# A change to a kernel

A Trainium2 kernel in raw Bass. Each change is traced through the code before it is run; then its result is given, and at the end why.

## The inputs

From the reference program:

~~~python
D_MODEL = 1024
BATCH = 1
SEQ = 512
DEPTH = 1
CHUNK = 64
EPS = 1e-6
RWKV_HEAD = 64
RWKV_HEADS = 8
RWKV_WIDTH = RWKV_HEADS * RWKV_HEAD
DECAY_LORA = 64
ICLR_LORA = 64
GATE_LORA = 128
GN_EPS = 64e-5
MLSTM_HEADS = 4
MLSTM_DK = 64
MLSTM_DV = 128
MLSTM_QK = MLSTM_HEADS * MLSTM_DK
MLSTM_WIDTH = MLSTM_HEADS * MLSTM_DV
CONV_WIDTH = 4
GATE_SOFTCAP = 15.0
MIX_WIDTH = RWKV_WIDTH + MLSTM_WIDTH
RWKV_COLS = 3 * RWKV_WIDTH + DECAY_LORA + ICLR_LORA + GATE_LORA
MLSTM_COLS = 2 * MLSTM_QK + 2 * MLSTM_WIDTH + 2 * MLSTM_HEADS
IN_COLS = RWKV_COLS + MLSTM_COLS
N_GROUPS = 4
EXPERTS_PER_GROUP = 8
N_EXPERTS = N_GROUPS * EXPERTS_PER_GROUP
TOP_K = 2
D_EXPERT = 256
D_CONV = D_MODEL
CONV_WIDTH_2 = 31
SSM_EXPAND = 2
D_INNER = SSM_EXPAND * D_MODEL
HEAD_DIM = 64
N_SSM_HEADS = D_INNER // HEAD_DIM
D_STATE = 128
SSM_CONV_WIDTH = 4
D_XBC = D_INNER + 2 * N_GROUPS * D_STATE
D_FF = ((8 * D_MODEL // 3 + 255) // 256) * 256
NORM_EPS = 1e-6
LN_EPS = 1e-5
def setup_inputs(seed=0):
    out = dict(first_inputs(seed))
    for name, value in second_inputs(seed + 1).items():
        if name != "x":
            out[name + "_2"] = value
    return out
def setup_inputs(seed=0):
    import zlib
    import numpy as np
    out = dict(_drawn_inputs(seed))
    spreads = {}
    factors = {'ada_b': 4.462,
     'mix_norm_w': 7.935,
     'rwkv_w_up': 22.04,
     'rwkv_k_k': 200.0,
     'rwkv_k_a': 4.494,
     'rwkv_gn_w': 64.0,
     'rwkv_gn_b': 200.0,
     'mlstm_conv_b': 200.0,
     'mlstm_i_b': 64.0,
     'mlstm_hn_w': 64.0,
     'ffn_norm_w': 31.816,
     'moe_b_group': 64.0,
     'moe_b_router': 64.0,
     'b_ada_mix_2': 5.571,
     'conv_dw_b_2': 8.0,
     'conv_ln_w_2': 3.976,
     'conv_ln_b_2': 35.732,
     'ssm_conv_b_2': 8.0,
     'd_skip_2': 8.0,
     'ssm_norm_w_2': 3.068,
     'b_ada_ffn_2': 4.781,
     'rwkv_w0': 8.0,
     'mlstm_conv_w': 8.0,
     'mlstm_f_b': 8.0}
    for name, (base, spread) in spreads.items():
        noise = np.random.default_rng([zlib.crc32(name.encode()), seed]).standard_normal(out[name].shape)
        drawn = base * np.exp(spread * noise) if base else spread * noise
        out[name] = __import__('jax').numpy.asarray(drawn.astype(out[name].dtype))
    for name, factor in factors.items():
        out[name] = (out[name] * factor).astype(out[name].dtype)
    return out
~~~

## The kernel

This version passes the check below. Parts that the changes do not touch are left out, as marked.

~~~python
from contextlib import ExitStack
import numpy as np
import concourse.bass as bass
from concourse import mybir
ALU = mybir.AluOpType
ACT = mybir.ActivationFunctionType
F32 = mybir.dt.float32
F32R = mybir.dt.float32r
AX = mybir.AxisListType
P = 128
T = 512
D = 1024
# ... lines 13 to 15 left out
RING = 6
# ... lines 17 to 32 left out
CAP_E = 64
NO_SLOT = 2048
NG = 4
EG = 8
# ... lines 37 to 54 left out
CONSTS = [
    ("ident", 128), ("ones", 128), ("head_ones", 128), ("strict64", 64), ("causal64", 64), ("eye64", 64), ("spare", 64),
# ... lines 57 to 71 left out
MOD_LATE = 40
MOD_OUT = 64
MOD_RING = 4
FIRST = 6
SH_M, SC_M, G_M, SH_F, SC_F, G_F = (8 * i for i in range(6))
SH_2, SC_2, G_2, SH_3, SC_3, G_3 = (48 + 8 * i for i in range(6))
GOES_ON = {
# ... lines 79 to 152 left out
    "ln_scaled": ("rate_sums", 4),
    "merge_conv": ("rate_before", 4),
    "merge_ssm": ("bonus", 4),
# ... lines 156 to 162 stand in the diff
    "kept": ("x_moe", 8),
    "norm_weight": ("logits", 1),
    "kept_stored": ("x_half", 8),
# ... lines 166 to 176 left out
    "norm_out2_sum": ("norm_out_sum", 1),
    "norm_out2_std": ("norm_out_std", 1),
    "norm_out2_h": ("group_exp", 1),
# ... lines 180 to 191 stand in the diff
    "picks_ranked": ("r_ready", 16),
    "slots_done": ("ranks_done", 1),
    "group_arg": ("bv", 8),
    "second_arg": ("u", 8),
# ... lines 196 to 219 left out
    "sparse_prod": ("down_done", 0),
    "act_turned": ("combine_turned", 0),
# ... lines 222 to 232 left out
        self.engine, self.semaphore, self.count = engine, semaphore, 0
# ... lines 234 to 238 left out
def two_block_program(nc, x_d, w_d, mod_w_d, c_d, col_d, con_d, sma_d, lora_d, combine_d, h_d, y_d, x_kept_d, out_d):
    with ExitStack() as ctx:
        signals = {}
        def S(name):
            while name in GOES_ON:
                name = GOES_ON[name][0]
            if name not in signals:
                signals[name] = ctx.enter_context(nc.semaphore(name))
            return signals[name]
        def at_count(name, n):
            semaphore = S(name)
            while name in GOES_ON:
                name, before = GOES_ON[name]
                n = n + before
            return semaphore, n
# ... lines 254 to 275 left out
        bank = [ctx.enter_context(nc.psum_tensor(f"bank{b}", [P, T], F32)) for b in range(8)]
        def area(offset, *shape):
            n = int(np.prod(shape))
# ... lines 279 to 287 left out
        def constant(name, i=0, n=P, rows=P):
            return con[0:rows, CON[name] + i * n:CON[name] + i * n + n]
        def row_to_all(row, rows, lo=0):
            i = CON["ident"] + row
            return con[lo:lo + rows, i:i + 1].broadcast_to([rows, P])
# ... lines 293 to 295 left out
        ident, ones, head_ones = constant("ident"), constant("ones"), constant("head_ones")
# ... lines 297 to 300 left out
        LATE_SLOTS = [(0, late[:, 1, :], 128), (1, late[:, 2, :], 256), ("_a", arena[:, 0:D], 0), ("_b", arena[:, D:2 * D], 0)]
        OUT_SLOTS = [(0, late[:, 1, :], 224), (1, late[:, 2, :], 352), ("_out", arena[:, 8192:8192 + D], 0)]
# ... lines 303 to 359 left out
        def x_in(t, lo=0, n=T):
            return r_proj[:, t, PAD + lo:PAD + lo + n]
        at = {}
# ... lines 363 to 369 left out
        def m_rows(row, lo=0, n=T):
# ... lines 371 to 403 left out
        def pe_scores(pe, mm, take, tt):
            tok = slice(tt * P, tt * P + P)
# ... lines 406 to 415 left out
        def pe_values(pe, mm, take, tt):
            tok = slice(tt * P, tt * P + P)
# ... lines 418 to 451 left out
        def act_mlstm_gates(act, steps):
# ... lines 453 to 461 left out
            act.activation(m_rows(f_row), m_rows(f_row), ACT.Ln, bias=column("one", rows=MH)).then_inc(S("forget"), 1)
# ... lines 463 to 466 left out
        def act_v_tok(act):
            for tt in range(TT):
                act.wait_ge(*at_count("v_turned", tt + 1))
                act.activation(v_tok[:, tt, :], bank[at[("v_tok", tt)]][:, :], ACT.Copy).then_inc(S("v_tok"), 1)
# ... lines 471 to 511 left out
        def dve_gate_rows(dve, steps):
# ... lines 513 to 528 left out
            last_b = m_last.rearrange("h (c t) -> h c t", t=1).broadcast_to([MH, TT, P])
            dve.tensor_tensor(by_tile(m_rows(w_row)), by_tile(m_rows(max_row)), carried, ALU.subtract).then_inc(S("m_logs"), 1)
            dve.tensor_tensor(by_tile(m_rows(k_row)), by_tile(m_rows(g_row)), last_b, ALU.subtract).then_inc(S("m_logs"), 1)
            dve.tensor_tensor(m_small[0:MH, 8:8 + TT], m_last, m_small[0:MH, 4:4 + TT], ALU.subtract).then_inc(S("m_logs"), 1)
            dve.tensor_tensor(m_rows(f_row), m_rows(b_row), m_rows(max_row), ALU.subtract).then_inc(S("m_logs"), 1)
# ... lines 534 to 537 left out
        def dve_gate_cols(dve):
# ... lines 539 to 541 left out
            for h in range(MH):
                r = slice(64 * (h % 2), 64 * (h % 2) + 64)
# ... lines 544 to 546 left out
            for h in range(MH):
                dve.wait_ge(*at_count("max_done", h + 1))
                for tt in range(TT):
                    dve.tensor_scalar(decay[:, tt, h * P:h * P + P], bank[at[("max", h)]][:, tt * P:tt * P + P],
                                      m_cols[:, tt * MH + h:tt * MH + h + 1], 0.0, ALU.subtract, ALU.max).then_inc(S("decay_arg"), 1)
# ... lines 552 to 561 left out
            for tt in range(TT):
                dve.wait_ge(*at_count("decay", tt + 1))
                dve.tensor_tensor(decay[:, tt, :].rearrange("p (h t) -> p h t", h=MH), decay[:, tt, :].rearrange("p (h t) -> p h t", h=MH),
                                  constant("causal").rearrange("p (a t) -> p a t", a=1).broadcast_to([P, MH, P]), ALU.mult).then_inc(S("decay_masked"), 1)
# ... lines 566 to 605 left out
        sums = area(23656, RW, T)
# ... lines 607 to 619 left out
        level_t = area(4128, 2 * TT, 256)
        gn_square, gn_rate = area(4128, RW, P), area(4640, RW, P)
        silu_c2 = area(12384, D)
        ab = xT
        ring_words = ring[:, :, :].rearrange("p a b -> p (a b)")
        inv2 = ring_words[:, 0:8 * 512].rearrange("p (q n) -> p q n", q=8)
        prod = ring_words[:, 8 * 512:8 * 768].rearrange("p (q n) -> p q n", q=8)
        r_state = rstd[:, 1, 0:256].rearrange("p (n i) -> p n i", n=RW)
        chunk_p = rstd[:, 0, :].rearrange("p (r c x) -> p r c x", r=4, c=8)[:, :, :, 0:1]
        y_rwkv = area(6192 + 4 * TP, RW, TP)[:, :, PAD:TP]
        kk_square, kk_gain = hT[:, 0:4, :], hT[:, 4:8, :]
        def chains(k):
            first = 4 * (k // 2) + k % 2
# ... lines 633 to 640 stand in the diff
            pe.wait_ge(*at_count("r_lora", 2))
            for n in range(RW):
                out = take(("decay_up", n), ("rate", n + 1))
                mm(out[:, :], lora_up[0:64, n * P:n * P + P], r_proj[0:64, WA_TILE, PAD:TP]).then_inc(S("lora_done"), 1)
# ... lines 645 to 658 left out
            r_f, k_f, v_f = r_proj[:, 0:4, PAD:TP], r_proj[:, 4:8, PAD:TP], r_proj[:, 8:12, PAD:TP]
            def turn(i, src, tt):
                out = take(("r_tok", i, tt), ("r_tok", 4 * i + tt + 1))
# ... lines 662 to 676 stand in the diff
                for w in range(2):
                    for i in range(4):
                        for x, q in enumerate(chains(k)):
                            c = (w + x) % 2
# ... lines 681 to 698 stand in the diff
                def one(x, q, rows, half, c, i):
                    h = q % 2 + 2 * i
                    return mm(out[x][rows, c], ab[rows, q, 256 + i * 64:256 + i * 64 + 64], v_tok_r[rows, q // 2, h * 64:h * 64 + 64])
# ... lines 702 to 729 stand in the diff
            pe.wait_ge(*at_count("unit_done", M_TILES + R_TILES))
            for tt in range(TT):
                pairs("ab", tt, kk)
# ... lines 733 to 747 left out
                    left(1 + (s + 1) // 4, (s + 1) % 4)
                right(1 + s // 4, s % 4)
                beside(s)
# ... lines 751 to 758 stand in the diff
                    last.then_inc(S("u_done"), 1)
            pe.wait_ge(*at_count("r_tok", 2 * TT))
            for two in range(2):
                out = [take(("w_t", two, c), ("w_t", 2 * two + c + 1)) for c in range(2)]
                for a in range(2):
                    for i in range(4):
                        for par in range(2):
                            q, h = 4 * two + 2 * a + par, 2 * i + par
                            for c in range(2):
                                rows = slice(64 * c, 64 * c + 64)
                                last = mm(out[c][64 * par:64 * par + 64, a * 256 + i * 64:a * 256 + i * 64 + 64],
                                          kk_tok[rows, q // 2, h * 64:h * 64 + 64], inv2[rows, q, i * 64:i * 64 + 64])
# ... lines 771 to 773 left out
            def keys_values(c):
                tt, rows = c // 2, slice(64 * (c % 2), 64 * (c % 2) + 64)
# ... lines 776 to 792 left out
            for c in range(2 * TT):
                tt, half = divmod(c, 2)
                rows = slice(64 * half, 64 * half + 64)
                tok = slice(c * C64, c * C64 + C64)
                pe.wait_ge(*at_count("r_state", c + 1))
                out = [take(("ws", c, par), ("sa", 2 * c + par + 1)) for par in range(2)]
                for n in range(RW):
                    for par in range(2):
                        r = slice(64 * par, 64 * par + 64)
                        last = mm(out[par][rows, n * 64:n * 64 + 64], w_t[r, n, tok], r_state[r, n, :])
                last.then_inc(S("ws_done"), 1)
                y = take(("y", c), ("y_raw", c + 1))
                for par in range(2):
                    r = slice(64 * par, 64 * par + 64)
                    for n in range(RW):
                        last = mm(y[r, n * 64:n * 64 + 64], r_state[r, n, :], r_f[r, n, tok], n == 0, False)
# ... lines 809 to 829 left out
                if c >= 2 and half == 0:
                    group_mean(tt - 1)
                if c >= 3 and half == 1:
# ... lines 833 to 840 left out
        def act_rwkv(act, steps, upper_out):
# ... lines 842 to 869 left out
            for n in range(RW):
                act.wait_ge(*at_count("lora_done", 2 * RW + n + 1))
                act.activation(gate_r[:, n, :], bank[at[("g_up", n)]][:, :], ACT.Copy).then_inc(S("gate_r"), 1)
            for n in range(RW):
                act.wait_ge(*at_count("bonus_done", n + 1))
                act.activation(bonus[:, n, :], bank[at[("bonus_sum", n)]][:, :], ACT.Copy).then_inc(S("bonus_out"), 1)
            act.wait_ge(*at_count("r_ready", RW))
            def turned(i, tt):
# ... lines 878 to 888 stand in the diff
            act.activation(silu_c2, silu_c2, ACT.Silu).then_inc(S("silu_c"), 1)
            for k in range(4):
                for x, q in enumerate(chains(k)):
                    act.wait_ge(*at_count("bv_done", 2 * k + x + 1))
                    act.activation(ab[:, q, 256:512], bank[at[("bv", q)]][:, 0:256], ACT.Copy).then_inc(S("bv"), 1)
            product(1, 0)
            for s in range(20):
# ... lines 896 to 901 left out
                if s >= 8:
                    turned((s - 8) // 4 + 1, s % 4)
            for k in range(4):
                act.wait_ge(*at_count("mod_used", MOD_OUT))
                for x, q in enumerate(chains(k)):
                    act.wait_ge(*at_count("u_done", 2 * k + x + 1))
                    act.activation(u_tok[:, q // 2, :].rearrange("p (n two d) -> p n two d", n=4, two=2)[:, :, q % 2, :],
                                   four(bank[at[("u", q)]][:, 0:256]), ACT.Copy).then_inc(S("u"), 1)
            for two in range(2):
                for c in range(2):
                    act.wait_ge(*at_count("w_done", 2 * two + c + 1))
                    into = w_t[:, :, two * 256:two * 256 + 256].rearrange("p n (a c t) -> p n a c t", a=2, c=2)[:, :, :, c, :]
                    act.activation(into, bank[at[("w_t", two, c)]][:, :].rearrange("p (a n t) -> p n a t", a=2, n=4), ACT.Copy).then_inc(S("w_t"), 1)
# ... lines 915 to 927 left out
            def upper(tt):
                act.wait_ge(*(at_count("y_rwkv", tt + 1) if tt < TT - 1 else at_count("y_last", 1)))
                act.activation(y_hi_r[:, 0:RW, tt * P:tt * P + P], y_rwkv[:, :, tt * P:tt * P + P], ACT.Copy).then_inc(S("y_hi"), 1)
            act.preload_act_table_set(LN_EXP)
            for n in range(MH):
                act.activation(y_hi_r[:, RW + n, :], y_mlstm[:, n, :], ACT.Copy).then_inc(S("y_hi"), 1)
            for c in range(2 * TT):
                act.wait_ge(*at_count("y_in_done", c + 1))
                act.activation(y_rwkv[:, :, c * C64:c * C64 + C64], four(bank[at[("y", c)]][:, 0:256]), ACT.Copy).then_inc(S("y_raw"), 1)
# ... lines 937 to 954 left out
        def dve_shift(dve, t):
# ... lines 956 to 960 left out
            dve.tensor_tensor(shift_diff, x_in(t, -1), x_in(t), ALU.subtract).then_inc(S("shift_diff"), 1)
            dve.wait_ge(*at_count("shift_diff", t + 1))
            dve.scalar_tensor_tensor(x_in(t), shift_diff, column("rwkv_mu", t), x_in(t), ALU.mult, ALU.add).then_inc(S("shifted"), 1)
        def dve_rwkv(dve, steps, modulate, mod_bias, half_add):
# ... lines 965 to 968 left out
            for n in range(RW):
                dve.wait_ge(*at_count("rate", n + 1))
                dve.tensor_tensor_scan(sums[:, n, :], constant("reset64", 0, T), rate[:, n, :], 0.0, ALU.mult, ALU.add).then_inc(S("rate_sums"), 1)
            dve.wait_ge(*at_count("rate_sums", RW))
            for n in range(RW):
                dve.tensor_tensor(rate[:, n, :], sums[:, n, :], rate[:, n, :], ALU.subtract).then_inc(S("rate_before"), 1)
# ... lines 975 to 993 left out
            for i, (x, f) in enumerate(((kk, rate), (b_in, cum_inv), (r_proj[:, 4:8, PAD:TP], cum_inv))):
# ... lines 995 to 1004 left out
            def masked(kind, q, into, mask):
                out = bank[at[(kind, q)]][:, :].rearrange("p (i h t) -> p i h t", i=2, h=4)
                m = constant(mask, 0, 64).rearrange("p (a t) -> p a t", a=1).broadcast_to([P, 4, 64])
                dve.wait_ge(*at_count("pairs_done", (0 if kind == "ab" else 8) + q + 1))
                if kind == "ab":
                    m = constant(mask, 0, 64).rearrange("p (a t) -> p a t", a=1).broadcast_to([P, 8, 64])
                    dve.tensor_tensor(into[0].rearrange("p (h t) -> p h t", h=8), bank[at[(kind, q)]][:, :].rearrange("p (h t) -> p h t", h=8), m, ALU.mult).then_inc(S("pairs"), 1)
                else:
                    dve.tensor_tensor(four(into[0]), out[:, 0, :, :], m, ALU.mult)
                    dve.tensor_tensor(four(into[1]), out[:, 1, :, :], m, ALU.mult).then_inc(S("pairs"), 1)
            dve.wait_ge(*at_count("unit_done", M_TILES + R_TILES))
            for q in range(2 * TT):
                masked("ab", q, [ab[:, q, :]], "strict64")
                if q in (1, 3):
                    r_scaled(2 + q // 2)
            dve.wait_ge(*at_count("cum", 3 * RW))
# ... lines 1021 to 1040 stand in the diff
                done = [MOD_LATE + 4 + min(20, x + sum(x > y for y in (9, 11, 13, 15))) for x in (s, s + 1)]
                modulate(*done)
            mod_bias(MOD_LATE, MOD_OUT)
            def scaled(tt):
# ... lines 1045 to 1055 left out
            for c in range(2 * TT):
                tt, half = divmod(c, 2)
                rows = slice(64 * half, 64 * half + 64)
                dve.wait_ge(*at_count("ws_done", c + 1))
                if tt >= 2 and half == 0:
                    dve.wait_ge(*at_count("y_in_done", 2 * tt - 2))
                for par in range(2):
                    by_par = lambda x: x.rearrange("p (n two d) -> p n two d", n=4, two=2)[:, :, par, :]
                    dve.scalar_tensor_tensor(by_par(sa[rows, tt % 2, :]), four(bank[at[("ws", c, par)]][rows, 0:256]), -1.0, by_par(u_tok[rows, tt, :]),
                                             ALU.mult, ALU.subtract).then_inc(S("sa"), 1)
# ... lines 1066 to 1071 left out
                if c >= 4 and half == 0:
                    scaled(tt - 2)
                if c >= 2 and half == 0:
# ... lines 1075 to 1092 left out
            dve.tensor_tensor(y_rwkv_r[:, :, tt * P:tt * P + P], y, y_hi_r[:, 0:RW, tt * P:tt * P + P].bitcast(F32), ALU.subtract).then_inc(S("y_last"), 1)
        def pool_rwkv(pool, steps, lower_out):
            for l in range(6):
                for k in range(4):
                    for x, q in enumerate(chains(k)):
# ... lines 1098 to 1106 stand in the diff
                        pool.wait_ge(*at_count("bonus_out", k + 1))
                        pool.tensor_tensor(bonus[:, k, :], bonus[:, k, :], x_in(8 + k), ALU.mult).then_inc(S("bonus"), 1)
            for n in range(MH):
                pool.wait_ge(*at_count("y_hi", n + 1))
                pool.tensor_tensor(y_mlstm_r[:, n, :], y_mlstm[:, n, :], y_hi_r[:, RW + n, :].bitcast(F32), ALU.subtract).then_inc(S("y_lo"), 1)
# ... lines 1112 to 1115 left out
            for tt in range(TT - 1):
# ... lines 1117 to 1124 left out
                pool.tensor_tensor(y_rwkv_r[:, :, tt * P:tt * P + P], y, y_hi_r[:, 0:RW, tt * P:tt * P + P].bitcast(F32), ALU.subtract).then_inc(S("y_lo"), 1)
# ... lines 1126 to 1133 left out
        first, second = area(7656, TT, EG), area(7696, TT, EG)
# ... lines 1135 to 1157 left out
        more = lambda *places: [more_ring[:, y, :] for y in places]
# ... lines 1159 to 1174 left out
        def pe_moe(pe, mm, flip, take, unit, freed):
# ... lines 1176 to 1186 left out
            for tt in range(TT):
                last = mm(out[:, tt * 36:tt * 36 + 36], router_t[0:36, tt * P:tt * P + P], ident[0:36, 0:36], False, True)
# ... lines 1189 to 1193 left out
            mm(out[:, 0:P], constant("causal"), assigned[:, :, :].rearrange("p t e -> p (t e)"), True, False)
# ... lines 1195 to 1201 left out
            for n in range(2 * TT):
                for i in range(2):
                    half = slice(CAP_E * i, CAP_E * i + CAP_E)
                    last = mm(out[half, 0:2 * PAIRS].rearrange("p (v e) -> p v e", v=2), slot_of[:, n, :],
# ... lines 1206 to 1223 left out
        def pe_dense(pe, mm, weights):
# ... lines 1225 to 1227 left out
            last.then_inc(S("combine_turned"), 1)
            def pair(p):
# ... lines 1230 to 1245 left out
                for n in range(KD):
# ... lines 1247 to 1252 left out
                    if p < PAIRS - 1 or n < KD - 1:
                        last.then_inc(S("down_done"), 1)
            for p in range(PAIRS):
                pair(p)
        def act_moe(act, steps):
            act.wait_ge(*at_count("tok_rstd", 1))
            for i in range(2 * TT):
                tt, half = divmod(i, 2)
# ... lines 1261 to 1267 left out
            act.activation(exp_g[:, :, :], exp_g[:, :, :], ACT.Exp).then_inc(S("group_exp"), 1)
# ... lines 1269 to 1276 left out
        def act_dense(act):
            for par in range(2):
                act.wait_ge(*at_count(f"h_stored{par}", 16 * TT // 2))
            act.wait_ge(*at_count("combine_turned", 1))
            act.activation(combine_t[0:NE, :], bank[4][0:NE, :], ACT.Copy).then_inc(S("combine_t"), 1)
# ... lines 1282 to 1298 left out
        def dve_moe(dve, steps):
# ... lines 1300 to 1338 left out
            dve.tensor_tensor(exp_g[:, :, :], gl, wide(gm, NG), ALU.subtract).then_inc(S("group_arg"), 1)
            dve.tensor_tensor(m2, m2, m1, ALU.subtract).then_inc(S("second_arg"), 1)
# ... lines 1341 to 1356 left out
            dve.wait_ge(*at_count("group_exp", 1))
# ... lines 1358 to 1370 left out
        def dve_dense(dve, pick, w1, w2):
# ... lines 1372 to 1383 left out
            def pair(p, first=False, last=False):
# ... lines 1385 to 1395 left out
                for n in range(KD):
                    if last and n == KD - 1:
                        dve.wait_ge(*at_count("unit_done", at["moe_units"] + MOE_UNITS))
                    else:
                        dve.wait_ge(*at_count("down_done", p * KD + (n + 1)))
# ... lines 1401 to 1427 left out
        def pe_sparse(pe, mm, flip, weights):
# ... lines 1429 to 1453 left out
            def down(p):
                w = [weights(p, 8 + i) for i in range(4)]
                pe.wait_ge(*at_count("sparse_act", p + 1))
                for half in range(2):
                    if p:
                        pe.wait_ge(*at_count("sparse_y", p * 2 + (half - 1)))
# ... lines 1460 to 1483 left out
        def act_sparse(act):
# ... lines 1485 to 1495 left out
            def act_out(p):
                act.wait_ge(*at_count("act_turned", p + 1))
                act.activation(sparse_act, bank[3][:, 0:2 * P], ACT.Copy).then_inc(S("sparse_act"), 1)
# ... lines 1499 to 1520 left out
        def dve_sparse(dve):
# ... lines 1522 to 1524 left out
            def rows_back(p, par, stored, units):
                for half in range(2):
# ... lines 1527 to 1532 left out
                    dve.tensor_copy(y_rows[:, par, half * 512:half * 512 + 512], bank[4 + half][:, :]).then_inc(S("sparse_y"), 1)
# ... lines 1534 to 1616 left out
        def pe_mix2(pe, mm, flip, take, project, project_both, norm_added, rotation):
# ... lines 1618 to 1688 left out
            def dt_rows(k):
                hi, lo = h_tiles[k]
# ... lines 1691 to 1797 left out
        def act_mix2(act, steps):
            first = at["first_split"]
# ... lines 1800 to 1817 left out
            def raw_out(g, r):
# ... lines 1819 to 1824 left out
                act.activation(xbc_raw[:, i, PAD:TP], bank[at[("xbc", g, i)]][:, :], ACT.Copy).then_inc(S("xbc_raw"), 1)
# ... lines 1826 to 1845 left out
            def b_out(g):
# ... lines 1847 to 1849 left out
                act.activation(b_tok2[:, :, :].rearrange("p a b -> p (a b)"), bank[at[("b_tok", g)]][:, :], ACT.Copy).then_inc(S("b_tok"), 1)
# ... lines 1851 to 1869 left out
            def two_heads(n):
                act.activation(two_heads_r[n % 2][:, :].rearrange("p (o a) -> p o a", o=2),
                               head_r[:, 2 * n:2 * n + 2].bitcast(F32).rearrange("p (o a) -> p o a", a=1).broadcast_to([P, 2, 64]),
                               ACT.Copy).then_inc(S("two_heads"), 1)
# ... lines 1874 to 1885 left out
            act.activation(row_tmp[0:NE, :], row_tmp[0:NE, :], ACT.Ln, bias=column("one", rows=NE)).then_inc(S("dt_log"), 1)
# ... lines 1887 to 1978 left out
            for k in range(16):
                act.activation(ssm_hi_r[:, k, :], y_ssm[:, k, :], ACT.Copy).then_inc(S("ssm_hi"), 1)
            act.wait_ge(*at_count("c_3_landed", 16))
            act.activation(silu_c, silu_c, ACT.Silu).then_inc(S("silu_c"), 1)
            def merged_upper(n):
                act.wait_ge(*at_count("merged", n + 1))
                act.activation(merged_hi_r[:, n, :], merged[n], ACT.Copy).then_inc(S("merged_hi"), 1)
# ... lines 1986 to 1996 left out
        def dve_mix2(dve, steps, modulate, mod_bias):
# ... lines 1998 to 2034 left out
            def cb_out(g):
                dve.wait_ge(*at_count("cb_done", g + 1))
                dve.tensor_tensor(cb[:, :, :], bank[at[("cb", g)]][:, :].rearrange("p (c t) -> p c t", c=TT),
                                  constant("causal").rearrange("p (a t) -> p a t", a=1).broadcast_to([P, TT, P]), ALU.mult).then_inc(S("cb"), 1)
# ... lines 2039 to 2095 left out
            dve.tensor_scalar(later_r[:, :], constant("causal"), -LATER, LATER, ALU.mult, ALU.add).then_inc(S("later"), 1)
            dve.tensor_copy(ident_r[:, :], ident).then_inc(S("later"), 1)
            dve.tensor_tensor(head_r[:, :], ident[:, 0:NE], ident[:, NE:2 * NE], ALU.add).then_inc(S("later"), 1)
            dve.tensor_scalar(acs_r[2 * NE:P, :], constant("reset128", 0, T)[2 * NE:P, :], 0.0, None, ALU.mult).then_inc(S("later"), 1)
# ... lines 2100 to 2109 left out
            dve.tensor_tensor(tiles(row_tmp), tiles(row_acs), last_acs.rearrange("h (c t) -> h c t", t=1).broadcast_to([NE, TT, P]),
                              ALU.subtract).then_inc(S("end_arg"), 1)
# ... lines 2112 to 2116 left out
            dve.tensor_tensor(row_dtw[0:NE, :], row_tmp[0:NE, :], row_dt[0:NE, :], ALU.mult).then_inc(S("rows"), 1)
            dve.wait_ge(*at_count("later", 5))
            dve.tensor_tensor(acs_r[NE:2 * NE, :], row_acs[0:NE, :], acs_r[0:NE, :].bitcast(F32), ALU.subtract).then_inc(S("later"), 1)
# ... lines 2120 to 2175 left out
            for k in range(KD):
                dve.wait_ge(*at_count("conv_hi", k + 1))
                dve.wait_ge(*at_count("conv_act", k + 1))
                dve.tensor_tensor(conv_y_r[:, k, :], conv_y[:, k, :], conv_hi_r[:, k, :].bitcast(F32), ALU.subtract).then_inc(S("conv_lo"), 1)
# ... lines 2180 to 2192 left out
            for k in range(16):
                dve.wait_ge(*at_count("ssm_hi", k + 1))
                dve.tensor_tensor(y_ssm_r[:, k, :], y_ssm[:, k, :], ssm_hi_r[:, k, :].bitcast(F32), ALU.subtract).then_inc(S("ssm_lo"), 1)
            def merged_lower(n):
                dve.wait_ge(*at_count("merged_hi", n + 1))
                dve.tensor_tensor(merged_r[n][:, :], merged[n], merged_hi_r[:, n, :].bitcast(F32), ALU.subtract).then_inc(S("merged_lo"), 1)
# ... lines 2199 to 2351 left out
        def pool_split(pool, first, count, before, homes=2):
            def split(u, landed, used, done):
                pool.wait_ge(*at_count(f"landed{u % RING}", landed))
                pool.wait_ge(*at_count("unit_done", used))
                hi, w = hi_unit(u), ring[:, u % RING, :]
# ... lines 2357 to 2373 left out
        def _(pe):
# ... lines 2375 to 2378 left out
            def mm(out, lhsT, rhs, start=True, stop=True):
                return pe.matmul(out, lhsT, rhs, start=start, stop=stop, skip_group_check=True)
# ... lines 2381 to 2383 left out
            def take(key, freed_by, b=None):
                if b is None:
                    b = turn[0] % rotation[0]
                    turn[0] = (b + 1) % rotation[0]
                if freed[b] is not None:
                    pe.wait_ge(*at_count(*freed[b]))
                freed[b] = freed_by
                at[key] = b
                return bank[b]
            def project_split(key, freed_by, rhs, ready, counts, b=None):
                out = None
                n = len(rhs)
                for u in range(-(-n // 8)):
# ... lines 2397 to 2402 left out
                    for k in range(min(8, n - 8 * u)):
# ... lines 2404 to 2406 left out
                        hi, lo = rhs[i]
# ... lines 2408 to 2412 left out
            def project_both(keys, rhs, ready, beside=None):
# ... lines 2414 to 2421 left out
                for k in range(KD):
# ... lines 2423 to 2425 left out
                    hi, lo = rhs[k]
# ... lines 2427 to 2446 left out
            def first_units():
                outs = [take(("m", u), ("m_proj", u + 1)) for u in range(FIRST)]
                for k in range(KD):
                    hi, lo = h_tiles[k]
# ... lines 2451 to 2473 left out
            for i in range(2):
                out = take(("gate", i), ("gate_raw", i + 1))
                for k in range(KD):
                    w_hi, w_lo = (w[:, k, 4 * i:4 * i + 4] for w in (gates_hi_r, gates_lo_r))
                    hi, lo = h_tiles[k]
# ... lines 2479 to 2501 left out
            def out_half(part, n, b=None):
# ... lines 2503 to 2508 left out
                for k in range(4):
# ... lines 2510 to 2512 left out
                    hi, lo = y_tiles[4 * part + k]
# ... lines 2514 to 2559 left out
        def _(sp):
            def load_mod(i):
                if i < MOD_ARENA:
                    slot, into = i % MOD_RING, mod_ring[:, i % MOD_RING, :]
                    if i >= MOD_RING:
                        sp.wait_ge(*at_count("mod_used", i - MOD_RING + 1))
                elif i < MOD_LATE:
                    slot, into = 1, late[:, 2, :]
                    sp.wait_ge(*at_count("mod_used", i))
                elif i < MOD_OUT:
                    slot, into, _ = LATE_SLOTS[(i - MOD_LATE) % 4]
                    sp.wait_ge(*at_count("mod_used", max(MOD_LATE, i - 3)))
                else:
                    slot, into, _ = OUT_SLOTS[(i - MOD_OUT) % 3]
# ... lines 2574 to 2576 left out
            def load_unit(u):
                if u >= 2 * RING:
                    sp.wait_ge(*at_count("unit_done", u - RING + 1))
                into = first_w[:, u, :] if u < FIRST else ring[:, u % RING, :]
# ... lines 2581 to 2924 left out
def _units(w, columns=None):
# ... lines 2926 to 2986 left out
def const_array():
# ... lines 2988 to 2994 left out
    same = s // 64 == t // 64
# ... lines 2996 to 3003 left out
    tok = np.arange(T)
# ... lines 3005 to 3017 left out
    rows = lambda w: w.reshape(KD, P, -1).transpose(1, 0, 2).reshape(P, -1)
# ... lines 3019 to 3051 left out
~~~

## The check

Each version is built for the chip and then run in the instruction-level simulator with its race detector on. The run must end, and the outputs must be finite and agree with the reference within bounds. A version can fail by a data race, a semaphore race, a deadlock, NaN or inf, wrong values, a read of memory that it has not written, or a refusal by the build. The simulator fills memory that was never written with NaN and refuses most reads of bytes that still belong to an earlier tile.

## Change 1, to the kernel above

~~~diff
--- before.py
+++ after.py
@@ -156,7 +156,7 @@
     "merged": ("picks_ranked", 1),
     "x_mix2": ("r_state", 8),
     "ffn_act": ("pairs", 16),
-    "x_ffn2": ("inv", 48),
+    "x_ffn2": ("inv", 44),
     "norm_ffn_square": ("norm_mix_square", 8),
     "norm_ffn_sum": ("norm_mix_sum", 1),
     "norm_ffn_std": ("norm_mix_std", 1),
@@ -180,12 +180,12 @@
     "router_done": ("bonus_done", 4),
     "h_turned": ("r_turned", 16),
     "ranks_done": ("pairs_done", 16),
-    "down_done": ("ox_done", 40),
-    "combine_turned": ("xox_done", 48),
+    "down_done": ("ox_done", 20),
+    "combine_turned": ("xox_done", 44),
     "rows_turned": ("w_done", 4),
     "sparse_down": ("bv_done", 8),
     "y_turned": ("u_done", 8),
-    "group_exp": ("prod", 40),
+    "group_exp": ("prod", 20),
     "second_exp": ("gn_square", 4),
     "h_tok": ("gn_std", 4),
     "logits": ("tok_rstd", 1),
@@ -633,8 +633,15 @@
             return first, first + 2
         def n_level(l, k, x):
             return 8 * l + 2 * k + x + 1
-        def n_prod(l, k, x):
-            return 8 * (l - 1) + 2 * k + x + 1
+        def n_last(k):
+            return n_level(4, 3, 1) + k + 1
+        def n_prod(l, k):
+            return 4 * (l - 1) + k + 1
+        def of_chains(x, k, lo=0, hi=256):
+            first, last = chains(k)
+            return x[:, first:last + 1:last - first, lo:hi]
+        def by_chain(x):
+            return x.rearrange("p (x n) -> p x n", x=2)
         def four(x):
             return x.rearrange("p (h t) -> p h t", h=4)
         def pe_rwkv(pe, mm, flip, take, out_half):
@@ -662,15 +669,18 @@
                 for n in range(RW):
                     last = flip(out[:, n * P:n * P + P], src[:, n, tt * P:tt * P + P])
                 last.then_inc(S("r_turned"), 1)
+            def chunk_half(c):
+                return slice(64 * c, 64 * c + 64)
             def pairs(kind, tt, rhs):
                 out = [take((kind, 2 * tt + par), ("pairs", (0 if kind == "ab" else 8) + 2 * tt + par + 1)) for par in range(2)]
                 for j in range(4):
                     for i, lhs in enumerate((b_in, k_f)):
                         for c in range(2):
                             tok = slice(tt * P + 64 * c, tt * P + 64 * c + 64)
+                            into = chunk_half(1 - c if kind == "ab" and i == 0 else c)
                             for par in range(2):
                                 rows = slice(64 * par, 64 * par + 64)
-                                last = mm(out[par][64 * c:64 * c + 64, i * 256 + j * 64:i * 256 + j * 64 + 64], lhs[rows, j, tok], rhs[rows, j, tok])
+                                last = mm(out[par][into, i * 256 + j * 64:i * 256 + j * 64 + 64], lhs[rows, j, tok], rhs[rows, j, tok])
                                 if j == 3 and i == 1 and c == 1:
                                     last.then_inc(S("pairs_done"), 1)
             def crossed(k, one):
@@ -681,18 +691,22 @@
                             last = one(x, q, slice(64 * c, 64 * c + 64), slice(64 * c, 64 * c + 64), slice(i * 64, i * 64 + 64), i)
                             if w and i == 3:
                                 yield x, last
+            def over_chains(k):
+                for w in range(2):
+                    for i in range(4):
+                        for x, q in enumerate(chains(k)):
+                            c = (w + x) % 2
+                            yield q, chunk_half(c), chunk_half(1 - c), slice(i * 64, i * 64 + 64), slice(256 + i * 64, 256 + i * 64 + 64), slice(x * 256 + i * 64, x * 256 + i * 64 + 64)
             def level_zero(k):
                 for x, q in enumerate(chains(k)):
                     pe.wait_ge(*at_count("level", n_level(0, k, x)))
-                out = [take(("xx", 0, q), ("inv", n_level(0, k, x))) for x, q in enumerate(chains(k))]
-                def plain(x, q, rows, half, c, i):
-                    return mm(out[x][rows, c], ident[rows, half], level_t[rows, q, c])
-                def turned(x, q, rows, half, c, i):
-                    return mm(out[x][rows, 256 + i * 64:256 + i * 64 + 64], level_t[rows, q, c], ident[rows, half])
-                for x, last in crossed(k, plain):
-                    pass
-                for x, last in crossed(k, turned):
-                    last.then_inc(S("xox_done"), 1)
+                turned = take(("turned", 0, k), ("inv", n_level(0, k, 0)))
+                plain = take(("plain", 0, k), ("inv", n_level(0, k, 1)))
+                for q, own, other, a, b, to in over_chains(k):
+                    last_b = mm(turned[other, to], level_t[other, q, a], ident[other, other])
+                    last_a = mm(plain[own, to], ident[other, other], level_t[other, q, a])
+                last_b.then_inc(S("xox_done"), 1)
+                last_a.then_inc(S("xox_done"), 1)
             def values(k):
                 out = [take(("bv", q), ("bv", 2 * k + x + 1)) for x, q in enumerate(chains(k))]
                 pe.wait_ge(*at_count("r_tok", TT))
@@ -702,28 +716,26 @@
                 for x, last in crossed(k, one):
                     last.then_inc(S("bv_done"), 1)
             def left(l, k):
-                for x, q in enumerate(chains(k)):
+                for x in range(2):
                     pe.wait_ge(*at_count("level", n_level(l, k, x)))
-                    pe.wait_ge(*at_count("inv", n_level(l - 1, k, x)))
-                out = [take(("ox", l, q), ("prod", n_prod(l, k, x))) for x, q in enumerate(chains(k))]
-                def one(x, q, rows, half, c, i):
-                    return mm(out[x][rows, c], level_t[rows, q, c], inv2[rows, q, 256 + i * 64:256 + i * 64 + 64])
-                for x, last in crossed(k, one):
-                    last.then_inc(S("ox_done"), 1)
+                pe.wait_ge(*at_count("inv", n_level(l - 1, k, 0)))
+                out = take(("ox", l, k), ("prod", n_prod(l, k)))
+                for q, own, other, a, b, to in over_chains(k):
+                    last = mm(out[own, to], level_t[other, q, a], inv2[other, q, b])
+                last.then_inc(S("ox_done"), 1)
             def right(l, k):
-                out = [take(("xx", l, q), ("inv", n_level(l, k, x))) for x, q in enumerate(chains(k))]
-                for x in range(2):
-                    pe.wait_ge(*at_count("prod", n_prod(l, k, x)))
-                def turned(x, q, rows, half, c, i):
-                    return mm(out[x][rows, c], prod[rows, q, c], inv2[rows, q, c])
-                def plain(x, q, rows, half, c, i):
-                    return mm(out[x][rows, 256 + i * 64:256 + i * 64 + 64], inv2[rows, q, c], prod[rows, q, c])
-                for x, last in crossed(k, turned):
-                    if l == 5:
-                        last.then_inc(S("xox_done"), 1)
+                pe.wait_ge(*at_count("inv", n_level(l - 1, k, 1)))
                 if l < 5:
-                    for x, last in crossed(k, plain):
-                        last.then_inc(S("xox_done"), 1)
+                    turned = take(("turned", l, k), ("inv", n_level(l, k, 0)))
+                plain = take(("plain", l, k), ("inv", n_level(l, k, 1) if l < 5 else n_last(k)))
+                pe.wait_ge(*at_count("prod", n_prod(l, k)))
+                for q, own, other, a, b, to in over_chains(k):
+                    if l < 5:
+                        last_b = mm(turned[other, to], inv2[own, q, a], prod[own, q, a])
+                    last_a = mm(plain[own, to], prod[own, q, a], inv2[own, q, a])
+                if l < 5:
+                    last_b.then_inc(S("xox_done"), 1)
+                last_a.then_inc(S("xox_done"), 1)
             for tt in range(TT):
                 turn(0, v_f, tt)
             pe.wait_ge(*at_count("r_ready", 3 * RW))
@@ -751,8 +763,7 @@
             for k in range(4):
                 pe.wait_ge(*at_count("bv", 2 * k + 2))
                 out = [take(("u", q), ("u", 2 * k + x + 1)) for x, q in enumerate(chains(k))]
-                for x in range(2):
-                    pe.wait_ge(*at_count("inv", n_level(5, k, x)))
+                pe.wait_ge(*at_count("inv", n_last(k)))
                 def one(x, q, rows, half, c, i):
                     return mm(out[x][rows, c], inv2[rows, q, c], ab[rows, q, 256 + i * 64:256 + i * 64 + 64])
                 for x, last in crossed(k, one):
@@ -878,11 +889,10 @@
                 act.wait_ge(*at_count("r_turned", 4 * i + tt + 1))
                 act.activation((v_tok_r, kk_tok, b_tok, k_tok_r)[i][:, tt, :], bank[at[("r_tok", i, tt)]][:, :], ACT.Copy).then_inc(S("r_tok"), 1)
             def product(l, k):
-                for x, q in enumerate(chains(k)):
-                    act.wait_ge(*at_count("ox_done", n_prod(l, k, x)))
-                    if l > 1:
-                        act.wait_ge(*at_count("xox_done", n_level(l - 1, k, x)))
-                    act.activation(prod[:, q, :], bank[at[("ox", l, q)]][:, 0:256], ACT.Copy).then_inc(S("prod"), 1)
+                act.wait_ge(*at_count("ox_done", n_prod(l, k)))
+                if l > 1:
+                    act.wait_ge(*at_count("xox_done", n_level(l - 1, k, 1)))
+                act.activation(of_chains(prod, k), by_chain(bank[at[("ox", l, k)]][:, :]), ACT.Copy).then_inc(S("prod"), 1)
             for tt in range(TT):
                 turned(0, tt)
             act.wait_ge(*at_count("c_2_landed", 16))
@@ -1021,20 +1031,22 @@
             steps.mark(dve.tensor_copy(chunk_p, cum_p[:, :, C64 - 1:T:C64]))
             dve.memset(r_state[:, :, :], 0.0).then_inc(S("r_state"), 1)
             steps.wait()
-            eye = constant("eye64", 0, 64).rearrange("p (a t) -> p a t", a=1).broadcast_to([P, 8, 64])
+            eye = constant("eye64", 0, 64).rearrange("p (x a t) -> p x a t", x=1, a=1).broadcast_to([P, 2, 4, 64])
             for k in range(4):
-                for x, q in enumerate(chains(k)):
-                    dve.wait_ge(*at_count("xox_done", n_level(0, k, x)))
-                    dve.tensor_tensor(inv2[:, q, :].rearrange("p (h t) -> p h t", h=8), eye,
-                                      bank[at[("xx", 0, q)]][:, :].rearrange("p (h t) -> p h t", h=8), ALU.subtract).then_inc(S("inv"), 1)
+                for part, (name, lo) in enumerate((("turned", 256), ("plain", 0))):
+                    dve.wait_ge(*at_count("xox_done", n_level(0, k, part)))
+                    dve.tensor_tensor(of_chains(inv2, k, lo, lo + 256).rearrange("p x (h t) -> p x h t", h=4), eye,
+                                      bank[at[(name, 0, k)]][:, :].rearrange("p (x h t) -> p x h t", x=2, h=4), ALU.subtract).then_inc(S("inv"), 1)
                 modulate(MOD_LATE + k, MOD_LATE + k + 1)
             for s in range(20):
                 l, k = 1 + s // 4, s % 4
-                n = 256 if l == 5 else 512
-                for x, q in enumerate(chains(k)):
-                    dve.wait_ge(*at_count("xox_done", n_level(l, k, x)))
-                    dve.wait_ge(*at_count("inv", n_level(l - 1, k, x)))
-                    dve.tensor_tensor(inv2[:, q, 0:n], inv2[:, q, 0:n], bank[at[("xx", l, q)]][:, 0:n], ALU.subtract).then_inc(S("inv"), 1)
+                dve.wait_ge(*at_count("inv", n_level(l - 1, k, 1)))
+                for part, (name, lo) in enumerate((("turned", 256), ("plain", 0))):
+                    if l == 5 and part == 0:
+                        continue
+                    dve.wait_ge(*at_count("xox_done", n_level(l, k, part) if l < 5 else n_last(k)))
+                    x = of_chains(inv2, k, lo, lo + 256)
+                    dve.tensor_tensor(x, x, by_chain(bank[at[(name, l, k)]][:, :]), ALU.subtract).then_inc(S("inv"), 1)
                 if s in (0, 2, 4, 6):
                     for q in (s, s + 1):
                         masked("rp", q, [r_b[:, q, :], r_k[:, q, :]], "causal64")
@@ -1098,9 +1110,9 @@
                         if l == 0:
                             pool.wait_ge(*at_count("pairs", q + 1))
                         elif l == 1:
-                            pool.wait_ge(*at_count("xox_done", n_level(0, k, x)))
+                            pool.wait_ge(*at_count("xox_done", n_level(0, k, 1)))
                         else:
-                            pool.wait_ge(*at_count("ox_done", n_prod(l - 1, k, x)))
+                            pool.wait_ge(*at_count("ox_done", n_prod(l - 1, k)))
                         pool.tensor_tensor(four(level_t[:, q, :]), four(ab[:, q, 0:256]),
                                            constant("levels", l, 64).rearrange("p (a t) -> p a t", a=1).broadcast_to([P, 4, 64]), ALU.mult).then_inc(S("level"), 1)
                     if l == 1:
~~~

### Trace

1. Diff by hunk:
- `GOES_ON`: offsets for `inv` 48→44, `ox_done` 40→20, `xox_done` 48→44, `prod` 40→20.
- Helpers: `n_last`, two-argument `n_prod`, `of_chains`, `by_chain`.
- `pairs`: for "ab" with i=0 the output goes to the other 64-partition half. `chunk_half` is new.
- `over_chains`, `level_zero`: banks "turned" and "plain" hold both chains of a k. `xox_done` rises by 2 per k.
- `left`: one bank per k, one `ox_done`. `right`: banks turned/plain, only plain at l=5.
- `u`: waits `n_last(k)`.
- ACT `product`: one copy for both chains.
- DVE: `inv2` updated by part across both chains.
- Pool: waits on the new counts.

2. Totals. `xox_done`: level 0 gives 4·2=8, levels 1 to 4 give 32, level 5 gives 4, so 44. `inv`: 8+32+4=44. `ox_done`: 20 calls of `left`, 20. `prod`: 20 calls of `product`, 20. All four offsets match. `n_last(0)` = n_level(4,3,1)+1 = 32+6+1+1+1 = 41 and `n_last(3)` = 44, contiguous after 40. `n_prod(1,0)`=1, `n_prod(5,3)`=20. A left-out line that used the old totals would matter, but none is printed.

3. Indices. chains(0)=(0,2), (1)=(1,3), (2)=(4,6), (3)=(5,7). `first:last + 1:last - first` is 0:3:2 for k=0 and 5:8:2 for k=3, two entries each, within 8. `x * 256 + i * 64` fills 512 fp32 words, one bank; `by_chain` splits it as 2×256 in the same x order. The shapes agree: [P,2,256] on both sides.

4. Is the half swap consistent? `pairs` puts chunk c's A block at half 1-c in columns 0:256. The mask runs over all partitions with 64-column patterns that serve both chunks, and Pool masks `ab[:, q, 0:256]` to `level_t` in place of partition. Contents of `strict64` and `levels` are built in left-out lines; each half holds a chunk with the same local geometry, and the previous version applied the same 64 columns to both, so the two halves must carry the same mask for both chunks to have been right. The same holds for `eye64`. In `over_chains`, own=half(c), other=half(1-c), so `level_t[other, q, a]` is chunk c's A. Columns 256:512 are not swapped; `values` and the `bv` copy use those at own rows. Consistent.

5. Algebra of level 0. `turned[other, to]` = level_t.T @ I = Aᵀ at the other half; `plain[own, to]` = I.T @ level_t = A at own. `ident[other, other]` is a diagonal block, hence identity. DVE puts eye−Aᵀ in `inv2` 256:512 and eye−A in 0:256. The old code had the same content per column range, with all rows at own. Now the b half sits at other.

6. Algebra of levels 1 to 5. `left`: level_t[other].T @ inv2[other, b], both chunk c's, output at own; `prod` at own. `right`: turned = inv2[own,a].T @ prod[own], old "plain" expression for 256:512, placed at other, where b lives. plain = prod[own].T @ inv2[own,a], old expression for 0:256, placed at own. `u` and `w_t` read only columns 0:256 at own rows. In every matmul the two operands share partitions. Values are unchanged.

7. Do two row tiles write one bank × quadrant? The Trainium skill, page "PSUM — Partial Sum Buffer", says that raises a collision. First trips, w=0, x=0: c=0, other=64..127. Level 0 turned: row 64 → column 64; plain: row 64 → column 0. x=1: c=1, other=0..63; turned: row 0 → column 0; plain: row 0 → column 64. With w=1 the halves exchange chains, but a given output half of a given bank is always fed by the same row half. `left`: own is always fed from other. `right`: turned[other] always from own, plain[own] always from own. `pairs`: bank `out[par]` is always fed from row half par, whichever `into`. Every matmul is start=True and none accumulates, so cleared has_written bits do not disturb data. No collision.

8. Bank handover. At level 0 the turned bank is freed by inv n_level(0,k,0), and DVE's part 0 reads exactly that bank before that increment; plain likewise by part 1. `ox` is freed by `prod` n_prod(l,k), whose single copy reads the whole bank. At l=5 plain is freed by n_last(k), which is DVE's 41+k. DVE reading turned while PE still runs the last plain matmul touches another bank, as `take` advances the rotation between them.

9. `last_b.then_inc` is attached after `last_a` is emitted. The increment belongs to the matmul instruction object. The page "TensorE: Matmul & The Clock Gate" says matmuls start and complete in program order, so count n_level(l,k,0) means all turned matmuls are done, and the next count all plain ones.

10. `inv2` hazards, middle trip s=9: l=3, k=1. DVE waits inv n_level(2,1,1)=20, covering its own two earlier writes. Then xox 27, writes b: the readers of that b are in `left(3,1)`, issued earlier on PE than `last_b`. `right(3,1)` does not read b, so the unfinished `last_a` is harmless. Then xox 28, writes a: its readers are both matmul streams of `right(3,1)`, done. PE side: `left(4,1)` waits inv n_level(3,1,0)=27, b written; `right(4,1)` waits 28, a written. Last trip s=19: waits inv 40, xox 44, increments inv to 44; `u` for k=3 waits 44; `w_t` comes after it. Closed.

11. `prod`: ACT for (l,k) waits ox_done n_prod(l,k) and xox n_level(l-1,k,1), the last `prod` read of `right(l-1,k)`, both streams. PE waits prod n_prod(l,k) before `right`. Could l=1 overwrite anything? It waits only on ox, but `left(1,k)` itself waited for inv from DVE, after DVE's `unit_done` wait. Closed.

12. `level_t`: Pool l=1 waits xox n_level(0,k,1), the last reader of level 0, covering both chains. l≥2 waits ox n_prod(l-1,k), the end of `left(l-1,k)`. Increments of `level` keep their order; `left` waits both x.

13. Deadlock by changed rotation? A `take` waits on an earlier PE user's consumer. `left(s+1)` precedes `right(s)`, needing inv(l-1) of its k, four steps older. prod(s) depends on ox(s) and an older xox. inv(s) depends on xox(s). Fewer takes per step put reuse further apart. The bodies of `beside` and of the ACT product calls are left out; the printed DVE order, inv(s), then pairs, then modulate, needs only PE work up to step s if each item is issued by then. No cycle appears in the printed lines.

14. Operand legality: DVE patterns are [P,2,4,64], three free dims. The skill's page on DVE scalar operands gives `s3s3d3_tt` three 3-D patterns, and partitions come from dim 0 separately, so it fits. There is one PSUM tensor input each; the other is SBUF. ACT copies PSUM to strided SBUF in two free dims. The name `x` in the DVE loop is later shadowed only inside comprehensions. Names `at[("xx", ...)]` have no printed reader left.

15. Weighing: counts, halves, row tiles and hazards all close. The riskiest access is DVE writing `inv2` columns 256:512 while plain matmuls still run; it is closed by `last_a = mm(plain[own, to], prod[own, q, a], inv2[own, q, a])`, which reads only a. The remaining doubt is in left-out lines using old counts. The forecast is a pass.

Verdict before the run: it passes the check (chance of passing: 87 in 100).

### Result

The version passed the check. It also gave the right result on a Trainium2 chip.

## Why change 1 passed

A near version failed with a data race:

~~~text
PsumBankConflict: PSUM bank conflict (core 0): PE WRITE(bank3) and the earlier PE WRITE(bank3) both use PSUM bank 3, partitions 64-95, and nothing orders them: the earlier instruction is PE instruction #1006 and engine PE is only synchronized with PE instructions through #927. PSUM collision: two Tensor Engine matmuls from different row tiles (stationary operands at SBUF partitions 64 and 0, tiling mode 64x64) write the same PSUM bank quadrant (partitions 64-127 and 64-127) without ordering. The PE array runs different row tiles of one tiling mode concurrently; on trn2 this is NRT error 1004 (PSUM_COLLISION) at 4 or more fp32 columns per matmul and silently wrong sums at 1-2 columns.
[cut]
~~~

From that version to this one (the hunks that bear on the fault; 6 others are left out):

~~~diff
--- before.py
+++ after.py
@@ -685,22 +692,20 @@
                             if w and i == 3:
                                 yield x, last
-            def both_ways(k, plain, turned, signal):
+            def over_chains(k):
                 for w in range(2):
                     for i in range(4):
                         for x, q in enumerate(chains(k)):
-                            own, other = chunk_half((w + x) % 2), chunk_half((w + x + 1) % 2)
-                            plain(x, q, own, other, slice(i * 64, i * 64 + 64), slice(256 + i * 64, 256 + i * 64 + 64))
-                            last = turned(x, q, own, other, slice(i * 64, i * 64 + 64), slice(256 + i * 64, 256 + i * 64 + 64))
-                            if w and i == 3:
-                                last.then_inc(signal, 1)
+                            c = (w + x) % 2
+                            yield q, chunk_half(c), chunk_half(1 - c), slice(i * 64, i * 64 + 64), slice(256 + i * 64, 256 + i * 64 + 64), slice(x * 256 + i * 64, x * 256 + i * 64 + 64)
             def level_zero(k):
                 for x, q in enumerate(chains(k)):
                     pe.wait_ge(*at_count("level", n_level(0, k, x)))
-                out = [take(("xx", 0, q), ("inv", n_level(0, k, x))) for x, q in enumerate(chains(k))]
-                def plain(x, q, own, other, a, b):
-                    return mm(out[x][own, a], ident[other, other], level_t[other, q, a])
-                def turned(x, q, own, other, a, b):
-                    return mm(out[x][other, b], level_t[other, q, a], ident[other, other])
-                both_ways(k, plain, turned, S("xox_done"))
+                turned = take(("turned", 0, k), ("inv", n_level(0, k, 0)))
+                plain = take(("plain", 0, k), ("inv", n_level(0, k, 1)))
+                for q, own, other, a, b, to in over_chains(k):
+                    last_b = mm(turned[other, to], level_t[other, q, a], ident[other, other])
+                    last_a = mm(plain[own, to], ident[other, other], level_t[other, q, a])
+                last_b.then_inc(S("xox_done"), 1)
+                last_a.then_inc(S("xox_done"), 1)
             def values(k):
                 out = [take(("bv", q), ("bv", 2 * k + x + 1)) for x, q in enumerate(chains(k))]
@@ -712,29 +717,24 @@
                     last.then_inc(S("bv_done"), 1)
             def left(l, k):
-                for x, q in enumerate(chains(k)):
+                for x in range(2):
                     pe.wait_ge(*at_count("level", n_level(l, k, x)))
-                    pe.wait_ge(*at_count("inv", n_level(l - 1, k, x)))
-                out = [take(("ox", l, q), ("prod", n_prod(l, k, x))) for x, q in enumerate(chains(k))]
-                for w in range(2):
-                    for i in range(4):
-                        a, b = slice(i * 64, i * 64 + 64), slice(256 + i * 64, 256 + i * 64 + 64)
-                        for x, q in enumerate(chains(k)):
-                            own, other = chunk_half((w + x) % 2), chunk_half((w + x + 1) % 2)
-                            last = mm(out[x][own, a], level_t[other, q, a], inv2[other, q, b])
-                            if w and i == 3:
-                                last.then_inc(S("ox_done"), 1)
+                pe.wait_ge(*at_count("inv", n_level(l - 1, k, 0)))
+                out = take(("ox", l, k), ("prod", n_prod(l, k)))
+                for q, own, other, a, b, to in over_chains(k):
+                    last = mm(out[own, to], level_t[other, q, a], inv2[other, q, b])
+                last.then_inc(S("ox_done"), 1)
             def right(l, k):
-                out = [take(("xx", l, q), ("inv", n_level(l, k, x))) for x, q in enumerate(chains(k))]
-                for x in range(2):
-                    pe.wait_ge(*at_count("prod", n_prod(l, k, x)))
-                def turned(x, q, own, other, a, b):
-                    return mm(out[x][own, a], prod[own, q, a], inv2[own, q, a])
-                def plain(x, q, own, other, a, b):
-                    return mm(out[x][other, b], inv2[own, q, a], prod[own, q, a])
+                pe.wait_ge(*at_count("inv", n_level(l - 1, k, 1)))
                 if l < 5:
-                    both_ways(k, plain, turned, S("xox_done"))
-                else:
-                    for x, last in crossed(k, lambda x, q, rows, half, c, i: turned(x, q, rows, half, c, None)):
-                        last.then_inc(S("xox_done"), 1)
+                    turned = take(("turned", l, k), ("inv", n_level(l, k, 0)))
+                plain = take(("plain", l, k), ("inv", n_level(l, k, 1) if l < 5 else n_last(k)))
+                pe.wait_ge(*at_count("prod", n_prod(l, k)))
+                for q, own, other, a, b, to in over_chains(k):
+                    if l < 5:
+                        last_b = mm(turned[other, to], inv2[own, q, a], prod[own, q, a])
+                    last_a = mm(plain[own, to], prod[own, q, a], inv2[own, q, a])
+                if l < 5:
+                    last_b.then_inc(S("xox_done"), 1)
+                last_a.then_inc(S("xox_done"), 1)
             for tt in range(TT):
                 turn(0, v_f, tt)
@@ -1034,18 +1032,20 @@
             dve.memset(r_state[:, :, :], 0.0).then_inc(S("r_state"), 1)
             steps.wait()
-            eye = constant("eye64", 0, 64).rearrange("p (a t) -> p a t", a=1).broadcast_to([P, 8, 64])
+            eye = constant("eye64", 0, 64).rearrange("p (x a t) -> p x a t", x=1, a=1).broadcast_to([P, 2, 4, 64])
             for k in range(4):
-                for x, q in enumerate(chains(k)):
-                    dve.wait_ge(*at_count("xox_done", n_level(0, k, x)))
-                    dve.tensor_tensor(inv2[:, q, :].rearrange("p (h t) -> p h t", h=8), eye,
-                                      bank[at[("xx", 0, q)]][:, :].rearrange("p (h t) -> p h t", h=8), ALU.subtract).then_inc(S("inv"), 1)
+                for part, (name, lo) in enumerate((("turned", 256), ("plain", 0))):
+                    dve.wait_ge(*at_count("xox_done", n_level(0, k, part)))
+                    dve.tensor_tensor(of_chains(inv2, k, lo, lo + 256).rearrange("p x (h t) -> p x h t", h=4), eye,
+                                      bank[at[(name, 0, k)]][:, :].rearrange("p (x h t) -> p x h t", x=2, h=4), ALU.subtract).then_inc(S("inv"), 1)
                 modulate(MOD_LATE + k, MOD_LATE + k + 1)
             for s in range(20):
                 l, k = 1 + s // 4, s % 4
-                n = 256 if l == 5 else 512
-                for x, q in enumerate(chains(k)):
-                    dve.wait_ge(*at_count("xox_done", n_level(l, k, x)))
-                    dve.wait_ge(*at_count("inv", n_level(l - 1, k, x)))
-                    dve.tensor_tensor(inv2[:, q, 0:n], inv2[:, q, 0:n], bank[at[("xx", l, q)]][:, 0:n], ALU.subtract).then_inc(S("inv"), 1)
+                dve.wait_ge(*at_count("inv", n_level(l - 1, k, 1)))
+                for part, (name, lo) in enumerate((("turned", 256), ("plain", 0))):
+                    if l == 5 and part == 0:
+                        continue
+                    dve.wait_ge(*at_count("xox_done", n_level(l, k, part) if l < 5 else n_last(k)))
+                    x = of_chains(inv2, k, lo, lo + 256)
+                    dve.tensor_tensor(x, x, by_chain(bank[at[(name, l, k)]][:, :]), ALU.subtract).then_inc(S("inv"), 1)
                 if s in (0, 2, 4, 6):
                     for q in (s, s + 1):
~~~

Without a wait or an explicit drain that orders them, the matmuls of tiling mode 64x64 must feed each 64-partition half of a PSUM bank from one row tile only, because the PE array runs matmuls of different row tiles of one tiling mode concurrently. The message and the PSUM page of the Trainium skill both say that unordered writes from different row tiles to one bank quadrant collide.

The near version put both products of a chain in one bank. In its `level_zero`, at w=0, x=0, `turned` wrote `out[x][other, b]` (partitions 64-127) from rows 64-127. At w=1, own and other swap, and `plain` wrote `out[x][own, a]` (again 64-127) from rows 0-63. Its `right` has the same conflict, with rows 0 at w=0 and rows 64 at w=1 meeting in 64-127. Both fit the message: bank 3, operands at 64 and 0, both writing 64-127. The message names no function, so the first pair is likely in `level_zero`.

This version gives each product its own bank: `turned = take(("turned", 0, k), ...)` and `plain = take(("plain", 0, k), ...)`. `turned[other, to]` is always fed from other rows at level 0, and `plain[own, to]` always from other rows. In `right`, both are always fed from own rows. Both chains share a bank, but within each product the output half alone fixes the row half, whatever the chain or w, so each half stays on one row tile. The DVE follows the split by subtracting `turned` into columns 256:512 and `plain` into 0:256 for both chains.

The trace in hindsight. The forecast was right. Step 7 decided it: it walked the row and column halves per bank and found one row tile per half. Its halves recount correctly, as do 44, 44, 20, 20 in step 2 and 20, 27, 28, 44 in step 10.

One false side remark, step 14: "shadowed only inside comprehensions". the parameter of `by_par = lambda x:` also shadows x, harmlessly.

Step 4 inferred that both halves hold the same `strict64`, `levels` and `eye64` masks from left-out lines. Step 13 left `beside` and the ACT product calls unseen, and step 14 inferred that three free dims fit. The simulator pass and the correct chip result settle these for this kernel and its inputs.

To carry over. When a change sends matmul outputs to the other partition half, list for every bank and output half the partitions of the stationary operand over all trips, and check that two row tiles of one tiling mode never write the same bank quadrant without a wait or an explicit drain between them.
